# A change to a kernel

A Trainium2 kernel in Tile. Each change is traced through the code before it is run; then its result is given, and at the end why.

## The inputs

From the reference program:

~~~python
D_MODEL = 1024
BATCH = 1
SEQ = 256
DEPTH = 1
ATT_Q_HEADS = 8
ATT_KV_HEADS = 2
ATT_HEAD_DIM = 64
WINDOW = 128
ATT_BLOCK = 128
GLA_HEADS = 4
GLA_DK = 64
GLA_DV = 128
GLA_GATE_RANK = 16
GLA_GATE_NORMALIZER = 16.0
GLA_CHUNK = 64
N_EXPERTS = 32
TOP_K = 4
D_EXPERT = 1024
SWIGLU_LIMIT = 7.0
SWIGLU_ALPHA = 1.702
MOE_BLOCK = 128
NORM_EPS = 1e-6
ATT_WIDTH = ATT_Q_HEADS * ATT_HEAD_DIM
ATT_KV_WIDTH = ATT_KV_HEADS * ATT_HEAD_DIM
GLA_K_WIDTH = GLA_HEADS * GLA_DK
GLA_V_WIDTH = GLA_HEADS * GLA_DV
MIX_WIDTH = ATT_WIDTH + GLA_V_WIDTH
IN_SPLITS = (ATT_WIDTH, ATT_KV_WIDTH, ATT_KV_WIDTH, GLA_K_WIDTH, GLA_K_WIDTH, GLA_V_WIDTH, GLA_V_WIDTH, GLA_GATE_RANK)
IN_WIDTH = 2 * ATT_WIDTH + 2 * ATT_KV_WIDTH + 2 * GLA_K_WIDTH + 2 * GLA_V_WIDTH + GLA_GATE_RANK - ATT_WIDTH
D_FF = 2816
A_HEADS = 8
A_HEAD_DIM = 64
A_WIDTH = A_HEADS * A_HEAD_DIM
MOBA_BLOCK = 256
MOBA_TOPK = 3
Q_CHUNK = 64
G_GROUPS = 8
G_CHUNK = 128
G_WIDTH = 512
G_GROUP_DIM = G_WIDTH // G_GROUPS
def setup_inputs(seed=0):
    out = dict(first_inputs(seed))
    for name, value in second_inputs(seed + 1).items():
        if name != "x":
            out[name + "_2"] = value
    return out
def setup_inputs(seed=0):
    import zlib
    import numpy as np
    out = dict(_drawn_inputs(seed))
    spreads = {}
    factors = {'g_post_mix': 4.626,
     'g_post_ffn': 8.0,
     'g_gla_norm': 2.715,
     'sinks': 4.359,
     'b_router': 3.606,
     'b_mlp1': 7.807,
     'b_mlp2': 8.0,
     'ffn1_norm_2': 2.792,
     'mix_norm_2': 2.812,
     'gmlp_ln_g_2': 8.0,
     'gmlp_ln_b_2': 45.82,
     'gmlp_b_s_2': 3.798,
     'b_gate_2': 8.0,
     'ffn2_norm_2': 3.149}
    for name, (base, spread) in spreads.items():
        noise = np.random.default_rng([zlib.crc32(name.encode()), seed]).standard_normal(out[name].shape)
        drawn = base * np.exp(spread * noise) if base else spread * noise
        out[name] = __import__('jax').numpy.asarray(drawn.astype(out[name].dtype))
    for name, factor in factors.items():
        out[name] = (out[name] * factor).astype(out[name].dtype)
    return out
~~~

## The kernel

This version passes the check below. Parts that the changes do not touch are left out, as marked.

~~~python
from contextlib import ExitStack
import numpy as np
import concourse.bass as bass
import concourse.tile as tile
from concourse import mybir
from concourse.bass import ds
from concourse._compat import with_exitstack
F32 = mybir.dt.float32
F32R = mybir.dt.float32r
BF16 = mybir.dt.bfloat16
I32 = mybir.dt.int32
U32 = mybir.dt.uint32
AF = mybir.ActivationFunctionType
OP = mybir.AluOpType
AX = mybir.AxisListType
ET = mybir.EngineType
T = 256
D = 1024
KD = D // 128
NE = 32
CAP = 64
FF = 2816
NF = FF // 128
EPS = 1e-6
NEG = -3.0e38
# ... lines 26 to 33 stand in the diff
    nc = tc.nc
    dbg = dbg or {}
    def dump(name, ap):
        if name in dbg:
            nc.gpsimd.dma_start(dbg[name], ap)
    const = ctx.enter_context(tc.tile_pool(name="const", bufs=1))
    xpool = ctx.enter_context(tc.tile_pool(name="xres", bufs=2))
    ring = ctx.enter_context(tc.tile_pool(name="ring", bufs=1))
    rst = ctx.enter_context(ExitStack())
    mconst = rst.enter_context(tc.tile_pool(name="mconst", bufs=1))
    b13 = mconst.tile([128, 2 * D], BF16, name="b13")
    oh3 = mconst.tile([128, NE], BF16, name="oh3")
    b2 = mconst.tile([32, D], F32, name="b2")
    psA = ctx.enter_context(tc.tile_pool(name="psA", bufs=4, space=bass.MemoryType.PSUM))
    psW = ctx.enter_context(tc.tile_pool(name="psW", bufs=4, space=bass.MemoryType.PSUM))
    ctx.enter_context(tc.manual_schedule())
    def acc(name):
        return psA.tile([128, 512], F32, name=name, tag="acc")
    def wps(name):
        return psW.tile([128, 512], F32, name=name, tag="w")
    chunks = []
    state = {"loaded": 0}
    slots = [(ring, "chunk", NA, 10 ** 9)] * NA
    slot_of = {}
    tiles = {}
    where = {}
    def add(key, *parts):
        where[key] = len(chunks)
        chunks.append(parts)
    def load_more():
        while state["loaded"] < len(chunks) and slots:
            i = state["loaded"]
            s = slots.pop(0)
            if i >= s[3]:
# ... lines 68 to 71 left out
            for view, src in chunks[i]:
                nc.sync.dma_start(view(t), src)
            state["loaded"] += 1
    def raw(key):
        return tiles[where[key]]
    def done(key):
        slots.append(slot_of[where[key]])
        load_more()
# ... lines 80 to 103 left out
    for e in range(n_experts):
        for k in range(KD):
            add(("m1", e, k), (flat(2048), I["w_mlp1"][0, e, k * 128:(k + 1) * 128, :]))
        for k in range(4):
            add(("m2", e, k), (cols(2, 1024), I["w_mlp2"][0, e, k * 256:(k + 1) * 256, :]
# ... lines 109 to 128 left out
    x_tok = xpool.tile([128, 2, D], F32, name="x_tok", tag="x")
# ... lines 130 to 135 left out
    for name, n in names:
        row[name] = r
        src = I[name] if len(I[name].shape) == 1 else I[name][0]
        nc.scalar.dma_start(vecs[r:r + n, :], src.rearrange("(c p) -> c p", p=128))
# ... lines 140 to 144 left out
    def bcast(name, n, src):
        t = const.tile([128, n], F32, name=name)
        nc.scalar.dma_start(t, bass.AP(tensor=src.tensor, offset=src.offset, ap=[[0, 128], [1, n]]))
# ... lines 148 to 159 left out
    ident = const.tile([128, 128], F32, name="ident")
# ... lines 161 to 166 left out
    nc.vector.memset(avg, 1.0 / D)
    pat = [[1, 128]]
    nc.gpsimd.affine_select(ident, ones, pat, OP.is_equal, 0.0, base=0, channel_multiplier=-1)
    nc.gpsimd.affine_select(upper, ones, pat, OP.is_ge, 0.0, base=0, channel_multiplier=-1)
    nc.gpsimd.affine_select(strict, ones, pat, OP.is_gt, 0.0, base=0, channel_multiplier=-1)
# ... lines 172 to 176 left out
    for q in range(4):
        nc.vector.tensor_copy(fold[32 * q:32 * q + 32, :], ident[0:32, 0:32])
# ... lines 179 to 198 left out
    slot1 = iota("slot1", CAP, 1)
# ... lines 200 to 202 left out
    def transpose(dst, src):
        nc.tensor.transpose(dst, src, ident)
    def split(pool, src, shape, name, tag, bufs, hi_view=None):
        hi = pool.tile(shape, F32R, name=name + "h", tag=tag + "h", bufs=bufs)
        lo = pool.tile(shape, F32R, name=name + "l", tag=tag + "l", bufs=bufs)
        nc.scalar.activation(hi, src, AF.Copy)
        nc.vector.tensor_tensor(lo, src, hi.bitcast(F32), op=OP.subtract)
        return hi, lo
    def mm3(ps, wl, xl, nk, first=True, k0=0):
        (wh, wo), (xh, xo) = wl, xl
        for k in range(nk):
            for a, b in ((wh(k), xh[:, k0 + k, :]), (wh(k), xo[:, k0 + k, :]), (wo(k), xh[:, k0 + k, :])):
                nc.tensor.matmul(ps, a, b, start=first, stop=False, skip_group_check=True)
# ... lines 216 to 227 left out
    class Rstd:
# ... lines 229 to 231 left out
        def add(self, c, square):
            if self.p is None:
                self.p = self.ps("st")
            g = c % 4
            nc.tensor.matmul(self.p[32 * g:32 * g + 32, :T], avg[:, 0:32], square, start=(c < 4), stop=(c >= 4),
                             tile_position=(0, 32 * g), skip_group_check=True)
        def tokens(self):
# ... lines 239 to 242 left out
            for b in range(2):
                nc.tensor.matmul(q[:, b:b + 1], part[:, b * 128:(b + 1) * 128], over32[:, 0:1], start=(b == 0),
                                 stop=(b == 1), skip_group_check=True)
# ... lines 246 to 249 left out
        def rows(self):
            u = self.ps("st3")
            for b in range(2):
                nc.tensor.matmul(u[:, b * 128:(b + 1) * 128], self.y[:, b:b + 1].to_broadcast([128, 128]), ident,
                                 start=(b == 0), stop=(b == 1), skip_group_check=True)
            return u[:, :T]
    def gain_split(pool, x, gain):
        hi = pool.tile([128, KD, T], F32R, name="nhi", tag="nhi", bufs=1)
        lo = pool.tile([128, KD, T], F32R, name="nlo", tag="nlo", bufs=1)
        for c in range(KD):
            nc.scalar.activation(hi[:, c, :], x[:, c, :], AF.Copy, scale=gain(c))
# ... lines 261 to 263 left out
    def rstd_of(pool, x):
# ... lines 265 to 272 left out
        nc.vector.tensor_copy(rs, st.rows())
        return rs
    def down3(banks, w, xh, xl, first):
        wh, wl = w
        for c in range(KD):
# ... lines 278 to 280 left out
            for a, b in ((wh[:, cs], xh), (wh[:, cs], xl), (wl[:, cs], xh)):
                nc.tensor.matmul(o, a, b, start=f, stop=False, skip_group_check=True)
# ... lines 283 to 286 left out
    class Attention:
# ... lines 288 to 291 left out
        def scores(self, i):
            pool, qT, kT, mask = self.pool, self.qT, self.kT(i), self.mask
            ps = [wps("sc0"), wps("sc1")]
            for s in range(2):
                r = slice(64 * s, 64 * s + 64)
                nc.tensor.matmul(ps[s][:, 128:384], qT[r, i, 128:256], kT[r, :], start=True, stop=False,
                                 skip_group_check=True)
                nc.tensor.matmul(ps[s][:, 0:128], qT[r, i, 0:128], kT[r, 0:128], start=False, stop=True,
                                 skip_group_check=True)
# ... lines 301 to 307 left out
            if self.sink is not None:
                sb = self.sink[:, None, 2 * i:2 * i + 2].to_broadcast([128, 2, 2])
# ... lines 310 to 313 left out
            for h in range(2):
                for b, sl in ((0, slice(0, 128)), (1, slice(128, 384))):
                    nc.scalar.activation(S[:, h, sl], S[:, h, sl], AF.Exp, bias=nm[:, b, h:h + 1],
                                         accum_out=l[:, b, h:h + 1])
            if self.sink is not None:
                nc.vector.tensor_tensor(l, l, es, op=OP.add)
            nc.vector.reciprocal(rl, l)
            for b, sl in ((0, slice(0, 128)), (1, slice(128, 384))):
                n = sl.stop - sl.start
                nc.vector.tensor_tensor(S[:, :, sl], S[:, :, sl], rl[:, b, :][:, :, None].to_broadcast([128, 2, n]),
                                        op=OP.mult)
        def values(self, i):
            S = self.S.pop(i)
            PT = self.pool.tile([128, 2, 3, 128], F32, name="PT", tag="PT", bufs=1)
            for h in range(2):
# ... lines 329 to 331 left out
                nc.scalar.activation(PT[:, h], pt[:, :384].rearrange("p (s q) -> p s q", s=3), AF.Copy)
            po = wps("pvo")
            for b in range(2):
                for s in range(2):
# ... lines 336 to 338 left out
                    if b == 0:
                        nc.tensor.matmul(o[:, 0:256], v, PT[:, s, 0:2, :], start=True, stop=False, skip_group_check=True)
                    else:
                        nc.tensor.matmul(o[:, 128:256], v, PT[:, s, 2, :], start=False, stop=True,
                                         skip_group_check=True)
            nc.scalar.activation(self.hi[:, i, :], po[:, :T], AF.Copy)
            nc.vector.tensor_tensor(self.lo[:, i, :], po[:, :T], self.hi[:, i, :].bitcast(F32), op=OP.subtract)
    class Units:
        def __init__(self, pool, bufs, ahead):
            self.pool, self.bufs, self.ahead = pool, bufs, ahead
            self.items, self.got, self.next = [], {}, 0
        def plan(self, key, view, last, spec=None):
            self.items.append((key, view, last, spec))
        def emit_to(self, n):
            while self.next < min(n, len(self.items)):
                key, view, last, spec = self.items[self.next]
                src = view(raw(key))
                hi = self.pool.tile([128, 1024], F32R, name="uh", tag="uh", bufs=self.bufs)
                lo = self.pool.tile([128, 1024], F32R, name="ul", tag="ul", bufs=self.bufs)
                vh, vl = (hi, lo) if spec is None else (spec(hi), spec(lo))
                nc.scalar.activation(vh, src, AF.Copy)
                nc.vector.tensor_tensor(vl, src, vh.bitcast(F32), op=OP.subtract)
                self.got[self.next] = (hi, lo)
                self.next += 1
                if last:
                    done(key)
        def get(self, i):
            self.emit_to(i + 1 + self.ahead)
# ... lines 367 to 372 left out
    modT = const.tile([128, 48], F32, name="modT")
# ... lines 374 to 379 left out
    def twice(j):
        return lambda t: t.rearrange("p (k n) -> p k n", n=256)[:, :, j * 64:(j + 1) * 64][:, :, None, :] \
            .to_broadcast([128, KD, 2, 64])
# ... lines 383 to 386 left out
    with ExitStack() as ph:
        P = ph.enter_context(tc.tile_pool(name="pre", bufs=1, side="right"))
# ... lines 389 to 401 left out
        nc.tensor.transpose(p[:, 128:160], cvec, ident[0:32, 0:32])
# ... lines 403 to 419 left out
        def modulate(i, ks):
            if 0 in ks:
                modp[i] = acc("modp")
            p = modp[i]
            for k in ks:
                w = raw(("ada", i, k))
# ... lines 426 to 428 left out
                done(("ada", i, k))
        def modulated(i):
# ... lines 431 to 436 left out
            nc.vector.tensor_tensor(modT[:, 16 * i:16 * i + 16].rearrange("p (g b) -> p b g", g=4),
# ... lines 438 to 446 left out
        rs = st.rows()
        xn = sq
        for c in range(0, KD, 2):
            nc.vector.tensor_tensor(xn[:, c:c + 2, :], xT[:, c:c + 2, :], rs[:, None, :].to_broadcast([128, 2, T]),
# ... lines 451 to 453 left out
        dump("mod0", modT[:, 0:16])
        nc.vector.scalar_tensor_tensor(gs[:, 0, :], modT[:, 8:16], 1.0, vT[:, 0:8], op0=OP.add, op1=OP.mult)
        ts = {}
        for c in range(KD + 1):
            if c < KD:
                t = ts[c] = E.tile([128, T], F32, name="nt", tag="nt", bufs=3)
                nc.vector.tensor_scalar(t, xn[:, c, :], gs[:, 0, c:c + 1], modT[:, c:c + 1], op0=OP.mult, op1=OP.add)
                nc.scalar.activation(h1h[:, c, :], t, AF.Copy)
# ... lines 462 to 464 left out
        Z = S0.enter_context(tc.tile_pool(name="att", bufs=1, side="right"))
# ... lines 466 to 485 left out
        def to_tok(src, dst):
            pt = wps("tt")
            for b in range(2):
                transpose(pt[:, b * 128:(b + 1) * 128], src[:, b * 128:(b + 1) * 128])
            nc.vector.tensor_copy(dst, pt[:, :256].rearrange("p (b c) -> p b c", b=2))
        def logit_shift():
            p = wps("lb")
            for k in range(KD):
                nc.tensor.matmul(p[:, 0:NE], modT[:, 24 + k:25 + k].to_broadcast([128, 128]), w_rt[:, k, :],
                                 start=(k == 0), stop=(k == KD - 1))
            nc.vector.tensor_tensor(lbias, p[:, 0:NE], rout_b, op=OP.add)
        def first_biases():
            for n in range(0, 2 * D, 512):
# ... lines 499 to 509 left out
        nc.scalar.dma_start(b2, I["b_mlp2"][0])
        nc.gpsimd.memset(oh3[96:128, :], 0.0)
        nc.gpsimd.memset(b13[96:128, :], 0.0)
        for q in range(3):
            nc.gpsimd.tensor_copy(oh3[32 * q:32 * q + 32, :], ident[0:32, 0:32])
        bT = Z.tile([128, 8, 64], F32, name="bT")
        gl = Z.tile([128, 512], F32, name="gl")
        qs, ks, kd, qe = (Z.tile([128, 2, T], F32, name=n) for n in ("qs", "ks", "kd", "qe"))
# ... lines 518 to 526 left out
        def gla_gate():
# ... lines 528 to 533 left out
            for b in range(2):
                nc.tensor.matmul(pz[:, b * 256:(b + 1) * 256], gaT[:, b * 128:(b + 1) * 128], w_up,
                                 start=(b == 0), stop=False, skip_group_check=True)
# ... lines 537 to 539 left out
            nc.scalar.activation(ge, ge, AF.Ln, bias=1.0)
            nc.vector.scalar_tensor_tensor(gl, pz, 0.0, ge, op0=OP.min, op1=OP.subtract)
            nc.vector.tensor_scalar(gl, gl, 1.0 / 16.0, None, op0=OP.mult)
        def gla_sums():
            pb = wps("bp")
            for j in range(2):
                for b in range(2):
                    nc.tensor.matmul(pb[:, j * 256 + b * 128:j * 256 + (b + 1) * 128],
                                     gl[:, b * 256 + j * 128:b * 256 + (j + 1) * 128], ublk,
                                     start=(j == 0 and b == 0), stop=False, skip_group_check=True)
# ... lines 550 to 552 left out
        def gla_scale():
            def g64(t):
                return t.rearrange("p j (n t) -> p (j n) t", t=64)
            mid = bT[:, :, 31:32].to_broadcast([128, 8, 64])
            last = bT[:, :, 63:64].to_broadcast([128, 8, 64])
            for dst, src, a, b in ((qs, gqT, bT, mid), (ks, gkT, mid, bT), (kd, gkT, last, bT), (qe, gqT, bT, None)):
                t = Z.tile([128, 8, 64], F32, name="gexp", tag="gexp", bufs=2)
                if b is None:
# ... lines 561 to 564 left out
                nc.vector.tensor_tensor(g64(dst), g64(src), t, op=OP.mult)
        def gla_scores():
            for h in range(4):
                pa = wps("pa")
                r = slice(64 * (h % 2), 64 * (h % 2) + 64)
                for b in range(2):
                    t = slice(b * 128, (b + 1) * 128)
                    nc.tensor.matmul(pa[:, b * 128:(b + 1) * 128], ks[r, h // 2, t], qs[r, h // 2, t],
                                     start=(b == 0), stop=False, skip_group_check=True)
                nc.vector.copy_predicated(AT[:, h, :, :], ublk_i[:, None, :].to_broadcast([128, 2, 128]),
# ... lines 575 to 580 left out
        def gla_states():
            for n in range(3):
                pkv = wps("pkv")
                r = slice(64 * (n % 2), 64 * (n % 2) + 64)
                for j in range(2):
                    nc.tensor.matmul(pkv[:, j * 256:(j + 1) * 256], kdt[r, n // 2, j, :],
                                     gv[r, n // 2, j * 256:(j + 1) * 256], start=(j == 0), stop=False,
                                     skip_group_check=True)
# ... lines 589 to 598 left out
        def gla_out(b):
            po = wps("po")
            for h in range(4):
                nc.tensor.matmul(po[:, h * 128:(h + 1) * 128], AT[:, h, b, :], gv[:, b, h * 128:(h + 1) * 128],
                                 start=(h == 0), stop=False, skip_group_check=True)
            for j in range(2):
                for c in range(2):
# ... lines 606 to 608 left out
                    nc.tensor.matmul(po[64 * c:64 * c + 64, j * 256:(j + 1) * 256], qe[:, j, n * 64:(n + 1) * 64],
                                     sts[:, n - 1, j, :], start=False, stop=False, skip_group_check=True)
            nc.scalar.activation(o_sb[:, b], po.rearrange("p (h v) -> p h v", h=4), AF.Copy)
# ... lines 612 to 621 left out
        def gla_end(h):
# ... lines 623 to 625 left out
            of = Z.tile([128, T], F32, name="of", tag="of", bufs=2)
            nc.vector.scalar_tensor_tensor(of, pt[:, :T], 0.5, sgT[:, h, :], op0=OP.mult, op1=OP.mult)
            nc.scalar.activation(mixh[:, 4 + h, :], of, AF.Copy)
# ... lines 629 to 634 left out
        def m(i, *ks):
            return lambda: modulate(i, ks)
        after = {
            6: pieces(gla_gate, lambda: A.scores(0), m(1, 0, 1)),
            7: pieces(gla_sums, lambda: A.scores(1)),
            8: pieces(lambda: A.values(0), m(1, 2, 3)),
            9: pieces(lambda: A.scores(2)),
            10: pieces(gla_scale, lambda: A.values(1), m(1, 4, 5, 6, 7)),
# ... lines 643 to 651 left out
        for u in range(19):
            ps = wps("proj")
            mm3(ps[:, :T], pair(U.get(u)), (h1h, h1l), KD)
            if u < 4:
                nc.scalar.activation(qT[:, u, :], ps[:, :T], AF.Copy)
            elif u < 6:
                nc.scalar.activation(kT[:, u - 4, :], ps[:, :T], AF.Copy)
            elif u == 6 or 11 <= u < 15:
                tmp = Y.tile([128, T], F32, name="vtmp", tag="vtmp", bufs=2)
                nc.scalar.activation(tmp, ps[:, :T], AF.Copy)
                tr.append((tmp, av if u == 6 else gv[:, :, (u - 11) * 128:(u - 10) * 128]))
            elif u < 9:
                nc.scalar.activation(gkT[:, u - 7, :], ps[:, :T], AF.Copy)
            elif u < 11:
                nc.scalar.activation(gqT[:, u - 9, :], ps[:, :T], AF.Copy, scale=0.125)
# ... lines 667 to 673 left out
                after[u]()
        S1.close()
        S3 = ph.enter_context(ExitStack())
        Y = S3.enter_context(tc.tile_pool(name="wout", bufs=1, side="right"))
        more_slots(rst, "ringb", NB, state["moe_end"])
        gla_norm()
        nc.vector.tensor_tensor(gs[:, 1, :], modT[:, 16:24], vT[:, 8:16], op=OP.mult)
        nc.vector.scalar_tensor_tensor(gs[:, 2, :], modT[:, 32:40], 1.0, vT[:, 16:24], op0=OP.add, op1=OP.mult)
        nc.vector.tensor_tensor(gs[:, 3, :], modT[:, 40:48], vT[:, 24:32], op=OP.mult)
        U = Units(Y, 2, 1)
        for j in range(4):
            rows2(U, ("out", j))
        y_ps = [acc("y") for _ in range(4)]
        for k in range(8):
            if k == 2:
                for h in range(4):
                    gla_end(h)
                dump("mixT", mixh.bitcast(F32))
            down3(y_ps, U.get(k), mixh[:, k, :], mixl[:, k, :], k == 0)
        S3.close()
        S0.close()
    with ExitStack() as ph:
        P = ph.enter_context(tc.tile_pool(name="moe", bufs=1, side="right"))
        RS = ph.enter_context(ExitStack())
        R = RS.enter_context(tc.tile_pool(name="route", bufs=1, side="right"))
        more_slots(rst, "ringc", NC, state["moe_end"])
        hth = P.tile([128, 2, D], F32R, name="hth")
        htl = P.tile([128, 2, D], F32R, name="htl")
        q1 = P.tile([128, 2, NE], F32, name="q1")
        gt2 = P.tile([128, 2, NE, 2], F32, name="gt2")
        nit = P.tile([128, NE], I32, name="nit")
        def select(qsl, n, tag="sel", bufs=2):
            sel = P.tile([128, 2, n, CAP], F32R, name="sel", tag=tag, bufs=bufs)
            for b in range(2):
# ... lines 708 to 737 stand in the diff
        for q in range(4):
            nc.scalar.activation(ysq[:, 2 * q:2 * q + 2, :], y_ps[q].rearrange("p (a t) -> p a t", a=2), AF.Square)
            st.add(2 * q, ysq[:, 2 * q, :])
            st.add(2 * q + 1, ysq[:, 2 * q + 1, :])
        for c in range(KD):
            nc.scalar.activation(yg[:, c, :], y_ps[c // 2][:, (c % 2) * 256:(c % 2) * 256 + 256], AF.Copy,
                                 scale=gs[:, 1, c:c + 1])
        st.tokens()
        rs = st.rows()
        x1 = xpool.tile([128, KD, T], F32, name="x1", tag="x")
        st = Rstd(R, wps)
        pl = wps("pl")
        for c in range(0, KD, 2):
            cs = slice(c, c + 2)
            nc.vector.tensor_tensor(yg[:, cs, :], yg[:, cs, :], rs[:, None, :].to_broadcast([128, 2, T]), op=OP.mult)
            nc.vector.tensor_tensor(x1[:, cs, :], yg[:, cs, :], xT[:, cs, :], op=OP.add)
            nc.scalar.activation(ysq[:, cs, :], x1[:, cs, :], AF.Square)
            for k in (c, c + 1):
                nc.scalar.activation(yg[:, k, :], x1[:, k, :], AF.Copy, scale=gs[:, 2, k:k + 1])
                st.add(k, ysq[:, k, :])
                g = k % 4
                nc.tensor.matmul(pl[32 * g:32 * g + 32, :T], w_rt[:, k, :], yg[:, k, :], start=(k < 4), stop=(k >= 4),
                                 tile_position=(0, 32 * g), skip_group_check=True)
        dump("x1T", x1)
        lpart = R.tile([128, T], F32, name="lpart")
        nc.scalar.activation(lpart, pl[:, :T], AF.Copy)
        yt = st.tokens()
        pl = wps("pl2")
        for b in range(2):
            nc.tensor.matmul(pl[:, b * 32:(b + 1) * 32], lpart[:, b * 128:(b + 1) * 128], fold, start=(b == 0),
                             stop=(b == 1), skip_group_check=True)
        rt = R.tile([128, 2, NE], F32, name="rt")
        for b in range(2):
# ... lines 771 to 774 left out
        for q in range(2):
            for b in range(2):
                for c in range(4):
                    transpose(pts[2 * q + b][:, c * 128:(c + 1) * 128], yg[:, q * 4 + c, b * 128:(b + 1) * 128])
                nc.scalar.activation(hth[:, b, q * 512:(q + 1) * 512], pts[2 * q + b], AF.Copy, scale=yt[:, b:b + 1])
        v8 = R.tile([128, 2, 8], F32, name="v8")
        i8 = R.tile([128, 2, 8], U32, name="i8")
        if8 = R.tile([128, 2, 8], F32, name="if8")
        for b in range(2):
            nc.vector.max(v8[:, b, :], rt[:, b, :])
        for b in range(2):
            nc.vector.max_index(i8[:, b, :], v8[:, b, :], rt[:, b, :])
        nc.vector.tensor_copy(if8, i8)
        oh = R.tile([128, 2, 4, NE], F32, name="oh")
        M = R.tile([128, 2, NE], F32, name="M")
        for b in range(2):
            nc.vector.tensor_tensor(oh[:, b], iota_e[:, None, :].to_broadcast([128, 4, NE]),
                                    if8[:, b, 0:4][:, :, None].to_broadcast([128, 4, NE]), op=OP.is_equal)
        for b in range(2):
            nc.vector.tensor_reduce(M[:, b, :], oh[:, b].rearrange("p k e -> p e k"), axis=AX.X, op=OP.add)
        pp = wps("pp")
        nc.tensor.matmul(pp[:, 0:32], strict, M[:, 0, :], start=True, stop=False, skip_group_check=True)
        nc.tensor.matmul(pp[:, 32:64], ones, M[:, 0, :], start=False, stop=False, skip_group_check=True)
        nc.tensor.matmul(pp[:, 32:64], strict, M[:, 1, :], start=False, stop=False, skip_group_check=True)
        nc.tensor.matmul(pp[:, 64:96], ones, M[:, 0, :], start=False, stop=False, skip_group_check=True)
        nc.tensor.matmul(pp[:, 64:96], ones, M[:, 1, :], start=False, stop=True, skip_group_check=True)
        ex = R.tile([128, 2, 4], F32, name="ex")
        es = R.tile([128, 2, 2], F32, name="esum")
        nc.vector.tensor_tensor(ex, v8[:, :, 0:4], v8[:, :, 0:1].to_broadcast([128, 2, 4]), op=OP.subtract)
        nc.scalar.activation(ex, ex, AF.Exp)
        nc.vector.scalar_tensor_tensor(q1, pp[:, 0:64].rearrange("p (b e) -> p b e", b=2), 1.0, M,
                                       op0=OP.add, op1=OP.mult)
        sel0 = group_select(0)
        for q in range(2):
            for b in range(2):
# ... lines 810 to 816 stand in the diff
        nc.vector.tensor_tensor(ex, ex, es[:, 1, :][:, :, None].to_broadcast([128, 2, 4]), op=OP.mult)
        for b in range(2):
            nc.vector.tensor_tensor(og[:, b], oh[:, b], ex[:, b, :][:, :, None].to_broadcast([128, 4, NE]), op=OP.mult)
            nc.vector.tensor_reduce(gt2[:, b, :, 1], og[:, b].rearrange("p k e -> p e k"), axis=AX.X, op=OP.add)
            nc.vector.tensor_copy(gt2[:, b, :, 0], tokid[:, b:b + 1].to_broadcast([128, NE]))
        ni = R.tile([128, 2, NE], F32, name="ni")
        nc.vector.tensor_scalar(ni[:, 0, :], pp[:, 64:96], float(CAP) + 0.5, None, op0=OP.is_gt)
        for j in range(2, T // CAP):
            nc.vector.tensor_scalar(ni[:, 1, :], pp[:, 64:96], float(j * CAP) + 0.5, None, op0=OP.is_gt)
            nc.vector.tensor_tensor(ni[:, 0, :], ni[:, 0, :], ni[:, 1, :], op=OP.add)
        nc.vector.tensor_copy(nit, ni[:, 0, :])
        gd = R.tile([128, 2, NE], F32, name="gd")
        gT = P.tile([32, T], F32, name="gT")
        nc.vector.tensor_copy(gd, gt2[:, :, :, 1])
        pt = wps("gtp")
        for b in range(2):
            transpose(pt[0:32, b * 128:(b + 1) * 128], gd[:, b, :])
        nc.scalar.activation(gT, pt[0:32, :T], AF.Copy)
        dump("gT", gT)
        RS.close()
        more_slots(rst, "ringd", ND, state["moe_end"])
        o_ps = [acc("moe_o") for _ in range(4)]
        def o_view(c):
            return o_ps[c // 2][:, (c % 2) * 256:(c % 2) * 256 + 256]
        def slots_of(e, sel, j, tg, sg):
            pm = wps("pm")
            for b in range(2):
                for c in range(2):
                    nc.tensor.matmul(pm[64 * c:64 * c + 64, 0:2], sel[:, b, j, :].bitcast(F32), gt2[:, b, e, :],
                                     start=(b == 0), stop=(b == 1), skip_group_check=True)
            nc.vector.tensor_copy(tg, pm[:, 0:2])
            if sg is not None:
                nc.vector.tensor_scalar(sg, iota_t, pm[:, 0:1], None, op0=OP.is_equal)
        def up_start(us, e):
            for r in range(2):
                for c in range(2):
                    nc.tensor.matmul(us[r][64 * c:64 * c + 64, :], oh3[:, e:e + 1].to_broadcast([128, CAP]),
                                     b13[:, (2 * r + c) * 512:(2 * r + c + 1) * 512], start=True, stop=False,
                                     skip_group_check=True)
        def up_k(us, w, k, xg, j):
            for r in range(2):
                for c in range(2):
                    nc.tensor.matmul(us[r][64 * c:64 * c + 64, :], xg[:, k, j * CAP:(j + 1) * CAP],
                                     w[:, (2 * r + c) * 512:(2 * r + c + 1) * 512], start=False,
                                     stop=(k == KD - 1), skip_group_check=True)
        def glu(us):
            a_sb = P.tile([128, 2, 256], F32, name="a_sb", tag="a_sb", bufs=2)
            for r in range(2):
                uv = us[r].rearrange("p (f s) -> p f s", s=2)
                g = P.tile([128, 256], F32, name="g", tag="g", bufs=2)
                s = P.tile([128, 256], F32, name="s", tag="s", bufs=2)
                l = P.tile([128, 256], F32, name="l", tag="l", bufs=2)
                nc.vector.tensor_scalar(g, uv[:, :, 0], 7.0, None, op0=OP.min)
                nc.scalar.activation(s, g, AF.Sigmoid, scale=1.702)
                nc.vector.tensor_scalar(l, uv[:, :, 1], -7.0, 7.0, op0=OP.max, op1=OP.min)
                nc.vector.tensor_tensor(g, g, s, op=OP.mult)
                nc.vector.scalar_tensor_tensor(a_sb[:, r, :], l, 1.0, g, op0=OP.add, op1=OP.mult)
            return a_sb
        def turn(a_sb, aT):
            pt = wps("apt")
            for r in range(2):
                for h in range(2):
                    transpose(pt[:, (2 * r + h) * 128:(2 * r + h + 1) * 128], a_sb[:, r, h * 128:(h + 1) * 128])
                nc.scalar.activation(aT[:, r * 256:(r + 1) * 256], pt[:, r * 256:(r + 1) * 256], AF.Copy)
        def down_q(yp, w, q, aT):
            r, c = q // 2, q % 2
            for h in range(2):
                for dh in range(2):
                    nc.tensor.matmul(yp[64 * dh:64 * dh + 64, :],
# ... lines 886 to 900 stand in the diff
        tgx = P.tile([128, 2], F32, name="tgx")
        aTx = P.tile([128, 512], F32, name="aTx")
        xgx = P.tile([128, KD, CAP], F32, name="xgx")
        def next_slots(e):
# ... lines 905 to 911 stand in the diff
            return sg
        def further(e):
            next_slots(e)
            us = [wps("u0"), wps("u1")]
            up_start(us, e)
# ... lines 917 to 923 stand in the diff
            turn(glu(us), aTx)
# ... lines 925 to 983 stand in the diff
        og = E.tile([128, KD, T], F32, name="og2")
        st = Rstd(E, wps)
        for q in range(4):
            nc.scalar.activation(osq[:, 2 * q:2 * q + 2, :], o_ps[q].rearrange("p (a t) -> p a t", a=2), AF.Square)
            st.add(2 * q, osq[:, 2 * q, :])
            st.add(2 * q + 1, osq[:, 2 * q + 1, :])
        for c in range(KD):
            nc.scalar.activation(og[:, c, :], o_view(c), AF.Copy, scale=gs[:, 3, c:c + 1])
        st.tokens()
        rs = st.rows()
        x2 = xpool.tile([128, KD, T], F32, name="x2", tag="x")
        for c in range(0, KD, 2):
            cs = slice(c, c + 2)
            nc.vector.tensor_tensor(og[:, cs, :], og[:, cs, :], rs[:, None, :].to_broadcast([128, 2, T]), op=OP.mult)
            nc.vector.tensor_tensor(x2[:, cs, :], og[:, cs, :], x1[:, cs, :], op=OP.add)
        dump("x2T", x2)
    with ExitStack() as ph:
        P = ph.enter_context(tc.tile_pool(name="blk2", bufs=1, side="right"))
        U = Units(P, 5, 3)
        def halves(key):
            U.plan(key, whole(0), False, k128)
            U.plan(key, whole(1), True, k128)
        def rows2(key):
            U.plan(key, lambda t: t[:, 0:1024], False)
            U.plan(key, lambda t: t[:, 1024:2048], True)
        order = {}
        def reg(name):
            order[name] = len(U.items)
        def plan_ffn(n):
            seq = []
            for f in range(NF):
                seq.append(("gu", f))
                if f:
                    seq.append(("d", f - 1))
            seq.append(("d", NF - 1))
            for kind, f in seq:
                p, a = divmod(f, 2)
# ... lines 1021 to 1028 left out
        def ffn(n, x, gain, seq, x_out):
# ... lines 1030 to 1032 left out
            for kind, f in seq:
                if kind == "gu":
# ... lines 1035 to 1037 left out
                    if rs is None:
# ... lines 1039 to 1041 left out
                    nc.vector.tensor_tensor(gu, ps.rearrange("p (a t) -> p a t", a=2),
                                            rs[:, None, :].to_broadcast([128, 2, T]), op=OP.mult)
# ... lines 1044 to 1047 left out
                else:
                    if dps is None:
# ... lines 1050 to 1082 left out
        with ExitStack() as mx:
# ... lines 1084 to 1091 left out
            m2 = mx.enter_context(ExitStack())
            W = m2.enter_context(tc.tile_pool(name="mix2a", bufs=1, side="right"))
# ... lines 1094 to 1096 left out
            m3 = m2.enter_context(ExitStack())
# ... lines 1098 to 1115 left out
            def to_tok2(src, dst):
                pt = wps("tt2")
                for b in range(2):
                    transpose(pt[:, b * 128:(b + 1) * 128], src[:, b * 128:(b + 1) * 128])
# ... lines 1120 to 1122 left out
            for j in IN2:
                for a in range(2):
                    kind, i = divmod(2 * j + a, 4)
                    ps = wps("z2")
                    mm3(ps[:, :T], pair(U.get(order[("in2", j, a)])), xn, KD)
                    if rs is None:
# ... lines 1129 to 1152 left out
                if j == IN2[5]:
                    for q in range(2):
# ... lines 1155 to 1157 left out
                        nc.scalar.activation(wT[:, q * 4:q * 4 + 4, :], pt.rearrange("p (g i) -> p g i", g=4), AF.Copy)
# ... lines 1159 to 1174 left out
            for i in range(4):
                pm = wps("mx")
                for s in range(2):
                    nc.tensor.matmul(pm[64 * s:64 * s + 64, :T], ident[0:32, 2 * i + s:2 * i + s + 1].to_broadcast([32, 64]),
                                     bs[:, None, :].to_broadcast([32, 2, 128]), start=True, stop=False,
                                     skip_group_check=True)
                for b in range(2):
                    for s in range(2):
                        g = 2 * i + s
                        nc.tensor.matmul(pm[64 * s:64 * s + 64, b * 128:(b + 1) * 128], vg[:, b, g * 64:(g + 1) * 64],
                                         wT[:, g, :], start=False, stop=False, skip_group_check=True)
                t = W3.tile([128, T], F32, name="gmt", tag="gmt", bufs=2)
                nc.vector.tensor_tensor(t, pm[:, :T], ug[:, i, :], op=OP.mult)
                nc.scalar.activation(gmh[:, i, :], t, AF.Copy)
# ... lines 1189 to 1191 left out
            W3 = m2.enter_context(tc.tile_pool(name="mix2c", bufs=1, side="right"))
            A = Attention(W3, q2, lambda i: k2[:, i, :], v2, lambda h: 64 * h, mask2, None, ath, atl)
            A.scores(0)
            for j in range(8):
                for a in range(2):
# ... lines 1197 to 1200 left out
                    nc.scalar.activation(gts[:, c, :], gts[:, c, :], AF.Tanh, scale=0.5, bias=hb[:, c:c + 1])
# ... lines 1202 to 1206 left out
            m2.close()
# ... lines 1208 to 1210 left out
            for s, act in (("bg", (gmh, gml)), ("ba", (ath, atl))):
                for j in range(2):
                    for a in range(2):
                        u = U.get(order[(s, j, a)])
                        for o in range(2):
# ... lines 1216 to 1221 left out
                            else:
# ... lines 1223 to 1225 left out
                                nc.scalar.activation(mgh[:, c, :], gts[:, c, :], AF.Copy)
# ... lines 1227 to 1252 left out
        o_tok = P.tile([128, 2, D], F32, name="o_tok", tag="sq", bufs=1)
        for b in range(2):
            for q in range(2):
                sl = slice(q * 512, (q + 1) * 512)
                if q:
                    nc.scalar.activation(o_tok[:, b, sl], pts[2 * b + q], AF.Copy, scale=y[:, b:b + 1])
# ... lines 1259 to 1282 left out
~~~

## The check

Each version is built for the chip and then run in the instruction-level simulator with its race detector on. The run must end, and the outputs must be finite and agree with the reference within bounds. A version can fail by a data race, a semaphore race, a deadlock, NaN or inf, wrong values, a read of memory that it has not written, or a refusal by the build. The simulator fills memory that was never written with NaN and refuses most reads of bytes that still belong to an earlier tile. Tile gives a tile its slot at its first write; tiles of one tag take their slots in the order in which the code first writes them, while other ready work may be reordered; a deadlock over slots is found when the kernel is built.

## Change 1, to the kernel above

~~~diff
--- before.py
+++ after.py
@@ -26,8 +26,8 @@
 GB = 2
 NA = 4
 NB = 2
-NC = 4
-ND = 2
+NC = 3
+ND = 3
 IN2 = (6, 7, 8, 9, 0, 1, 2, 3, 4, 5)
 @with_exitstack
 def body(ctx: ExitStack, tc: tile.TileContext, I, out, dbg=None, n_experts=NE):
@@ -708,30 +708,35 @@
                 nc.vector.tensor_tensor(sel[:, b, 0:n, :], slot1[:, None, :].to_broadcast([128, n, CAP]),
                                         qsl(b).to_broadcast([128, n, CAP]), op=OP.is_equal)
             return sel
-        def gather(sel, n, xg=None):
-            if xg is None:
-                xg = P.tile([128, KD, n * CAP], F32, name="xg", tag="xg", bufs=2)
+        def gather_rows(sel, n):
             w = n * CAP
-            for c in range(0, KD, 2):
+            xr = P.tile([128, D], F32, name="xr", tag="xr", bufs=1)
+            for q in range(2):
+                p = wps("xrp")
+                f = True
+                for b in range(2):
+                    for h in (hth, htl):
+                        nc.tensor.matmul(p[0:w, :], sel[:, b, 0:n, :], h[:, b, q * 512:(q + 1) * 512], start=f, stop=False,
+                                         skip_group_check=True)
+                        f = False
+                nc.scalar.activation(xr[0:w, q * 512:(q + 1) * 512], p[0:w, :], AF.Copy)
+            return xr
+        def gather_cols(xr, n, xg):
+            w = n * CAP
+            for q in range(0, KD, 4):
                 p = wps("xgp")
-                f = True
-                for a in range(2):
-                    for b in range(2):
-                        for h in (hth, htl):
-                            nc.tensor.matmul(p[:, a * w:(a + 1) * w], h[:, b, (c + a) * 128:(c + a + 1) * 128],
-                                             sel[:, b, 0:n, :], start=f, stop=False, skip_group_check=True)
-                            f = False
-                for a in range(2):
-                    nc.scalar.activation(xg[:, c + a, 0:w], p[:, a * w:(a + 1) * w], AF.Identity,
-                                         bias=modT[:, 24 + c + a:25 + c + a])
-            return xg
+                for c in range(4):
+                    nc.tensor.transpose(p[:, c * w:(c + 1) * w], xr[0:w, (q + c) * 128:(q + c + 1) * 128], ident[0:w, 0:w])
+                nc.vector.tensor_tensor(xg[:, q:q + 4, 0:w], p[:, 0:4 * w].rearrange("p (c s) -> p c s", c=4),
+                                        modT[:, 24 + q:28 + q][:, :, None].to_broadcast([128, 4, w]), op=OP.add)
+        def group_size(gi):
+            return min(GB, n_experts - gi * GB)
         def group_select(gi):
             e0 = gi * GB
-            n = min(GB, n_experts - e0)
+            n = group_size(gi)
             return select(lambda b: q1[:, b, e0:e0 + n][:, :, None], n)
-        def group(gi):
-            sel = group_select(gi)
-            return sel, gather(sel, min(GB, n_experts - gi * GB))
+        def group_tile(gi):
+            return P.tile([128, KD, group_size(gi) * CAP], F32, name="xg", tag="xg", bufs=2)
         ysq = R.tile([128, KD, T], F32, name="ysq")
         yg = R.tile([128, KD, T], F32, name="yg")
         st = Rstd(R, wps)
@@ -810,7 +815,9 @@
                 sl = slice(q * 512, (q + 1) * 512)
                 nc.vector.scalar_tensor_tensor(htl[:, b, sl], pts[2 * q + b], yt[:, b:b + 1],
                                                hth[:, b, sl].bitcast(F32), op0=OP.mult, op1=OP.subtract)
-        cur = sel0, gather(sel0, min(GB, n_experts))
+        xg0 = group_tile(0)
+        gather_cols(gather_rows(sel0, group_size(0)), group_size(0), xg0)
+        cur = sel0, xg0
         og = R.tile([128, 2, 4, NE], F32, name="og")
         nc.vector.tensor_reduce(es[:, 0, :], ex, axis=AX.X, op=OP.add)
         nc.vector.reciprocal(es[:, 1, :], es[:, 0, :])
@@ -886,15 +893,17 @@
                                      aT[:, (2 * r + h) * 128 + c * 64:(2 * r + h) * 128 + (c + 1) * 64],
                                      w[:, h * 1024 + dh * 512:h * 1024 + (dh + 1) * 512],
                                      start=(q + h == 0), stop=(q + h == 4), skip_group_check=True)
-        def spread(yp, tg, sg):
-            yh = P.tile([128, 512], F32R, name="yh", tag="yh", bufs=1)
-            yl = P.tile([128, 512], F32R, name="yl", tag="yl", bufs=1)
+        def rows_out(yp, tg, tag="y"):
+            yh = P.tile([128, 512], F32R, name="yh", tag=tag + "h", bufs=1)
+            yl = P.tile([128, 512], F32R, name="yl", tag=tag + "l", bufs=1)
             nc.scalar.activation(yh, yp, AF.Copy, scale=tg[:, 1:2])
             nc.vector.scalar_tensor_tensor(yl, yp, tg[:, 1:2], yh.bitcast(F32), op0=OP.mult, op1=OP.subtract)
+            return yh, yl
+        def spread(rows, sg):
             for dd in range(4):
                 for dh in range(2):
                     p = slice(64 * dh, 64 * dh + 64)
-                    for y in (yh, yl):
+                    for y in rows:
                         nc.tensor.matmul(o_view(dh * 4 + dd), y[p, dd * 128:(dd + 1) * 128], sg[p, :],
                                          start=False, stop=False, skip_group_check=True)
         NX = T // CAP - 1
@@ -905,7 +914,7 @@
             nc.vector.tensor_scalar(q1[:, :, e:e + 1], q1[:, :, e:e + 1], -float(CAP), None, op0=OP.add)
             sel = select(lambda b: q1[:, b, e:e + 1][:, :, None], 1, "sel1", 1)
             slots_of(e, sel, 0, tgx, None)
-            gather(sel, 1, xgx)
+            gather_cols(gather_rows(sel, 1), 1, xgx)
         def rows_of(tg):
             sg = P.tile([128, T], F32R, name="sg1", tag="sg1", bufs=1)
             nc.vector.tensor_scalar(sg, iota_t, tg[:, 0:1], None, op0=OP.is_equal)
@@ -917,7 +926,7 @@
             def load(key):
                 w = P.tile([128, 2048], F32, name="wx", tag="wx", bufs=1)
                 for view, src in chunks[where[key]]:
-                    nc.sync.dma_start(view(w), src)
+                    nc.gpsimd.dma_start(view(w), src)
                 return w
             for k in range(KD):
                 up_k(us, load(("m1", e, k)), k, xgx, 0)
@@ -925,59 +934,72 @@
             yp = wps("yp")
             for q in range(4):
                 down_q(yp, load(("m2", e, q)), q, aTx)
-            spread(yp, tgx, rows_of(tgx))
+            spread(rows_out(yp, tgx, "yx"), rows_of(tgx))
+        def slot_tiles(e, sel, j):
+            tg = P.tile([128, 2], F32, name="tg", tag="tg", bufs=2)
+            sg = P.tile([128, T], F32R, name="sg", tag="sg", bufs=2)
+            slots_of(e, sel, j, tg, sg)
+            return tg, sg
         ng = -(-n_experts // GB)
-        for gi in range(ng):
-            nxt = None
-            for j in range(min(GB, n_experts - gi * GB)):
-                e = gi * GB + j
-                if j == GB - 1 and gi + 1 < ng:
-                    nxt = group(gi + 1)
-                tg = P.tile([128, 2], F32, name="tg", tag="tg", bufs=2)
-                sg = P.tile([128, T], F32R, name="sg", tag="sg", bufs=2)
-                aT = P.tile([128, 512], F32, name="aT", tag="aT", bufs=2)
-                slots_of(e, cur[0], j, tg, sg)
-                more = nc.values_load(nit[0:1, e:e + 1], min_val=0, max_val=NX)
+        nsel = xr = late = None
+        nxt = slot_tiles(0, cur[0], 0)
+        for e in range(n_experts):
+            gi, j = divmod(e, GB)
+            tg, sg = nxt
+            aT = P.tile([128, 512], F32, name="aT", tag="aT", bufs=2)
+            more = nc.values_load(nit[0:1, e:e + 1], min_val=0, max_val=NX)
+            with tc.If(more > 0):
+                next_slots(e)
+            vs = [wps("v0"), wps("v1")]
+            us = [wps("u0"), wps("u1")]
+            up_start(us, e)
+            for h in range(2):
+                ks = range(4 * h, 4 * h + 4)
+                for k in ks:
+                    up_k(us, raw(("m1", e, k)), k, cur[1], j)
+                if h:
+                    a_sb = glu(us)
                 with tc.If(more > 0):
-                    next_slots(e)
-                us = [wps("u0"), wps("u1")]
-                vs = [wps("v0"), wps("v1")]
-                up_start(us, e)
-                for h in range(2):
-                    ks = range(4 * h, 4 * h + 4)
+                    if h == 0:
+                        up_start(vs, e)
                     for k in ks:
-                        up_k(us, raw(("m1", e, k)), k, cur[1], j)
+                        up_k(vs, raw(("m1", e, k)), k, xgx, 0)
                     if h:
-                        a_sb = glu(us)
-                    with tc.If(more > 0):
-                        if h == 0:
-                            up_start(vs, e)
-                        for k in ks:
-                            up_k(vs, raw(("m1", e, k)), k, xgx, 0)
-                        if h:
-                            turn(glu(vs), aTx)
-                    for k in ks:
-                        done(("m1", e, k))
-                turn(a_sb, aT)
-                if e == 0:
-                    for c in range(KD):
-                        nc.tensor.matmul(o_view(c), b2[:, c * 128:(c + 1) * 128], gT, start=(c % 2 == 0), stop=False,
-                                         skip_group_check=True)
+                        turn(glu(vs), aTx)
+                for k in ks:
+                    done(("m1", e, k))
+                if h == 0:
+                    if late is not None:
+                        spread(*late)
+                    else:
+                        for c in range(KD):
+                            nc.tensor.matmul(o_view(c), b2[:, c * 128:(c + 1) * 128], gT, start=(c % 2 == 0), stop=False,
+                                             skip_group_check=True)
+            if j == 0 and gi + 1 < ng:
+                nsel = group_select(gi + 1)
+                xr = gather_rows(nsel, group_size(gi + 1))
+            if j == GB - 1 and gi + 1 < ng:
+                xg = group_tile(gi + 1)
+                gather_cols(xr, group_size(gi + 1), xg)
+                cur = nsel, xg
+            if e + 1 < n_experts:
+                nxt = slot_tiles(e + 1, cur[0], (e + 1) % GB)
+            turn(a_sb, aT)
+            yp = wps("yp")
+            for q in range(4):
+                down_q(yp, raw(("m2", e, q)), q, aT)
+            late = rows_out(yp, tg), sg
+            with tc.If(more > 0):
                 yp = wps("yp")
                 for q in range(4):
-                    down_q(yp, raw(("m2", e, q)), q, aT)
-                spread(yp, tg, sg)
-                with tc.If(more > 0):
-                    yp = wps("yp")
-                    for q in range(4):
-                        down_q(yp, raw(("m2", e, q)), q, aTx)
-                    spread(yp, tgx, rows_of(tgx))
-                    with tc.If(more > 1):
-                        with tc.For_i(1, more, 1):
-                            further(e)
-                for q in range(4):
-                    done(("m2", e, q))
-            cur = nxt
+                    down_q(yp, raw(("m2", e, q)), q, aTx)
+                spread(rows_out(yp, tgx, "yx"), rows_of(tgx))
+                with tc.If(more > 1):
+                    with tc.For_i(1, more, 1):
+                        further(e)
+            for q in range(4):
+                done(("m2", e, q))
+        spread(*late)
         rst.close()
         E = ph.enter_context(tc.tile_pool(name="moe_end", bufs=1, side="right"))
         osq = E.tile([128, KD, T], F32, name="osq")
~~~

### Trace

1. Hunks in diff order.
 - `NC` 4→3, `ND` 2→3: slot counts of the weight rings "ringc" and "ringd".
 - `gather` becomes `gather_rows` (tag "xr", bufs=1, SBUF [128,1024] F32; PSUM "xrp" in tag "w") and `gather_cols` (PSUM "xgp", `xg`). `group` becomes `group_size` and `group_tile` (tag "xg", bufs=2).
 - `cur` for group 0 uses the two halves directly.
 - `spread` splits into `rows_out` (tags "yh"/"yl" or "yxh"/"yxl") and `spread`.
 - `next_slots` calls `gather_cols(gather_rows(sel, 1), 1, xgx)`.
 - `further` loads through `nc.gpsimd` and uses the "yx" tags.
 - The expert loop is flattened: `slot_tiles` one expert ahead, `late` spread one expert behind, rows of the next group gathered at j=0 and columns at j=1.

2. Shapes of `gather_rows`. With n=2, w=128: stationary `sel[:, b, 0:n, :]` is 128 partitions by 128 columns, moving `h[:, b, q*512:(q+1)*512]` is 512 columns, and the output `p[0:w, :]` is 512 fp32, one bank. Four matmuls per q, with `start=f` true only on the first. With n=1, w=64, only rows 0:64 of `p` and `xr` are written, and only `xr[0:w, ...]` is read later. Both halves q=0,1 are copied, so all 1024 columns exist. This place closes on `nc.scalar.activation(xr[0:w, q * 512:(q + 1) * 512], p[0:w, :], AF.Copy)`.

3. Shapes of `gather_cols`. For q=0 and 4, four transposes of [w,128] into `p[:, c*w:(c+1)*w]`; at w=128 they fill 512 columns, at w=64 they fill 256. Identity `ident[0:w, 0:w]` matches the input's partitions. The add takes one PSUM tensor and one SBUF tensor, `modT[:, 24+q:28+q]`; the Trainium skill's page on PSUM allows a VectorE instruction at most one PSUM tensor input, so it is legal. Columns 24..31 are the same shift values the old `bias` used per c. Values agree.

4. PSUM slots, tag "w", four banks. Expert e: `us` takes two, `vs` up to two inside the If. Does `spread(*late)` need a fifth? It writes only `o_view`, in tag "acc". `glu(us)` runs before the second If, so "apt" in `turn(glu(vs), aTx)` has banks free. The two "xrp" tiles come after the h loop, when `us` and `vs` have been read. No bank shortage there.

5. The accumulator start. Does any write to `o_view` precede the b2 matmuls with `start=(c % 2 == 0)`? At e=0, h=0, `late is None`, so the b2 branch runs; the first `spread` in any form is in the last If of e=0. Order on TensorE holds: matmuls start and complete in program order, by the Trainium skill's TensorE page. Closed.

6. Slots of `sg`, `tg`, "yh", "yl". Trip e=0: `slot_tiles(0)` before the loop, `slot_tiles(1)` at its end; `late` holds sg of 0. Trip e=1: `spread(*late)` at h=0 reads sg of 0 and yh/yl of 0; then `slot_tiles(2)` takes the slot of sg 0, and `rows_out` takes yh/yl again. Each old reader stands ahead of the new writer. At e=31 no `slot_tiles` follows, and the final `spread(*late)` reads expert 31. The If paths use "yx" tags, so they do not fall between `rows_out` and the late `spread` in tag "y". Closed.

7. Slots of "sel" and "xg". sel of group 1 is written at e=0; sel of group 0 is last read by `slot_tiles(1, cur[0], 1)` at the end of e=0: two buffers hold both. sel of group 2 comes at e=2, after that reader. `xg` of group 1 is written at e=1, after the h loop has read `xg` of group 0; bufs=2. `next_slots` has "sel1" and `xgx` of its own. Closed.

8. Slot of "xr": bufs=1. Who allocates it, in code order?
 - before the loop: xr#0, read at once by `gather_cols` into `xg0`.
 - e=0, first If, `next_slots(0)`: xr#1, read at once into `xgx`.
 - e=0, j=0, after the h loop: `xr = gather_rows(nsel, group_size(gi + 1))`, xr#2. Its reader is `gather_cols(xr, group_size(gi + 1), xg)` under `if j == GB - 1`, that is in trip e=1.
 - e=0, last If: `with tc.For_i(1, more, 1): further(e)`, whose first line is `next_slots(e)`, so `gather_rows(sel, 1)` allocates xr#3 of the same tag.
 - e=1, first If, `next_slots(1)`: xr#4.
 - e=1, after the h loop: the read of xr#2.
 The question is whether xr#3 can get a slot. There is one. xr#2 holds it until its last accessor, and that accessor stands in e=1, later than xr#3 and xr#4.

9. Could the reader of xr#2 be brought forward past xr#3? It writes a "w" tile, "xgp". Tiles of one tag are first written in code order, and between the two stand the tiles of `further(0)`: "xrp", "u0", "u1", "apt", "yp". "apt" is written by `turn(glu(us), aTx)`, whose `us` multiply `xgx`, which `next_slots(0)` fills from xr#3. So "xgp" of e=1 follows "apt" of `further(0)`, that follows xr#3, and xr#3 follows the release of xr#2, which follows "xgp". That is a closed cycle. Also, instructions outside an If cannot be interleaved with those inside. The kernel enters `tc.manual_schedule()` too, but the cycle does not rest on that.

10. Is the cycle avoided if the branch is not taken at run time? The slots are given when the kernel is built, and both the If and `For_i` bodies are traced whatever `more` holds. With n_experts=32 and GB=2, ng=16, so j=0 with `gi + 1 < ng` is true at e=0. The cycle stands for every input. Even without `further`, `next_slots(1)` in e=1 would ask for the slot ahead of the same reader.

11. Would it instead show as an overwrite of xr#2 by xr#3? A tile's release depends on all its accessors, the later `gather_cols` included, so the slot is withheld rather than handed on. The result is a stall, not stale data.

12. Remaining places. `load` in `further` on `nc.gpsimd` moves plain fp32 chunks into "wx" with no cast, legal there; bufs=1 only serialises. The b13/oh3 start matmuls are unchanged. `q1` columns of group gi+1 are untouched by `next_slots(e)`, which subtracts only in column e, whose selection is already taken. Space: "xr" adds 4 KiB and the yx pair 4 KiB per partition, and the ring counts move by one 8 KiB slot each way; the total cannot be formed from the printed lines.

13. Weighing. Values, PSUM and the delayed `spread` hold up. The single-buffer "xr" is held from j=0 to j=1 of the next expert while `next_slots`, through `further(0)` and then the first If of e=1, wants the same slot. That is certain on every schedule and is met when slots are assigned at build. A shortage of space cannot be shown. The forecast is a deadlock over the slot of tag "xr", found by the build.

Verdict before the run: it deadlocks (chance of passing: 4 in 100).

### Result

The version deadlocked.

~~~text
DeadlockException: Deadlock detected!
Tile xr_2356 (needed by I-2293, BassTileConditionalBlock from kernel.py::992) is waiting for a slot of tag 'xr' (without tag= or offset=, a tile's tag is its name) of pool 'moe' (bufs=1); all of that tag's slots are held by xr_2243.
If the tiles on a line above must be live at the same time, raise bufs= for their tag or give some of them another tag.
  line 1301, in kernel: with tile.TileContext(nc) as tc:
~~~

## Trying a fix

Steps 8 to 10 found it: xr_2243 matches xr#2, holding the one slot of bufs=1, and xr_2356, needed by conditional block I-2293, matches a `next_slots` rows tile. That path needs another slot; "wx", used only by `further`, is free there and adds no space.

~~~diff
--- before.py
+++ after.py
@@ -709,7 +709,7 @@
                                         qsl(b).to_broadcast([128, n, CAP]), op=OP.is_equal)
             return sel
-        def gather_rows(sel, n):
+        def gather_rows(sel, n, tag="xr"):
             w = n * CAP
-            xr = P.tile([128, D], F32, name="xr", tag="xr", bufs=1)
+            xr = P.tile([128, D], F32, name="xr", tag=tag, bufs=1)
             for q in range(2):
                 p = wps("xrp")
@@ -915,5 +915,5 @@
             sel = select(lambda b: q1[:, b, e:e + 1][:, :, None], 1, "sel1", 1)
             slots_of(e, sel, 0, tgx, None)
-            gather_cols(gather_rows(sel, 1), 1, xgx)
+            gather_cols(gather_rows(sel, 1, "wx"), 1, xgx)
         def rows_of(tg):
             sg = P.tile([128, T], F32R, name="sg1", tag="sg1", bufs=1)
~~~

Only group gathers now ask for "xr", each after the previous reader. In "wx", `gather_cols` reads the rows before `further` calls `load`, and every loaded chunk is used before the next, so no cycle remains there. The slot stays at 8 KiB, since 1024 columns fit in 2048. The remaining risks are the space total, which the deadlock may have hidden, and a race from the `nc.gpsimd` loads inside the loop. Chance of passing: 80 in 100.

The patched version passed the check.

The run confirms that the build no longer stops over "xr" and that the space total fits; the patched version was not run on a chip. It does not show whether a trip with `more > 1` entered `further`, so the race risk from the `nc.gpsimd` loads may be untested. The patch cures the fault. It gives up one overlap: the first `load` in `further` waits until `gather_cols` has read the rows in "wx".

## Why change 1 failed

The message shows a conditional block that waits for a slot which an earlier tile of the tag holds. The rule behind it is that a tile keeps its slot until all its accessors have run, and a conditional block cannot go ahead while a tile inside it needs a slot of a tag whose slots are all held by tiles that the block does not use. Before the change, `gather` went from PSUM straight into `xg` or `xgx`. No row tile in SBUF was shared between a group's gather and `next_slots`, so no row tile was held across the block.

On a chip. The build stops while the instructions are being ordered, so no program exists and nothing reaches a chip.

The trace in hindsight. Step 8 decided it, by numbering the allocations of "xr" up to the one in `further(e)`.

Recounted, these hold: two selections live in "sel", two tiles in `xg`, ng=16, 4 KiB for "xr".

Step 9 is incomplete: its tiles of `further(0)`, `"xrp", "u0", "u1", "apt", "yp"`, leave out "pm" and "xgp". The chain through "apt" still holds.

In step 12 the "8 KiB slot" of the rings rests on left-out tile lines.

For the places other than "xr", the pass of the patched version shows that the check raised nothing there, and the space total that step 13 left open fits.

To carry over. When a change lengthens the time that a tile stays live, list every other tile of its tag, those in conditional bodies included, that the code writes between the tile's first write and its last read, and check that `bufs` has a slot for all that must be live together.
